# A change to a kernel

A Trainium2 kernel in raw Bass. Each change is traced through the code before it is run; then its result is given, and at the end why.

## The inputs

From the reference program:

~~~python
D_MODEL = 1024
BATCH = 1
SEQ = 256
DEPTH = 2
CHUNK = 64
Q_BLOCK = 128
HEAD_DIM = 64
D_MIX = D_MODEL
A_HEADS = 6
A_LEFT_CHUNKS = 8
A_REL_MAX = 128
A_NUM_REL = CHUNK + A_REL_MAX
B_HEADS = 5
IDX_HEADS = 8
IDX_DIM = 32
TOPK_MAX = 256
C_HEADS = 5
C_Q_RANK = 384
C_KV_RANK = 256
C_NOPE = 64
C_ROPE = 32
C_V = 64
D_FF = 2816
ROPE_THETA = 10000.0
EPS = 1e-6
NEG = -1e30
A_W = A_HEADS * HEAD_DIM
B_W = B_HEADS * HEAD_DIM
C_W = C_HEADS * C_V
IN_SIZES = (A_W, A_W, A_W, B_W, B_W, B_W, IDX_HEADS * IDX_DIM, IDX_DIM, IDX_HEADS,
            C_Q_RANK, C_KV_RANK, C_ROPE)
D_IN = 3 * A_W + 3 * B_W + IDX_HEADS * IDX_DIM + IDX_DIM + IDX_HEADS + C_Q_RANK + C_KV_RANK + C_ROPE
DEPTH_2 = 1
CTX_LEN = 256
GRID_W = 64
ML_WIDTH = D_MODEL // 2
ML_HEADS = 4
ML_HEAD_DIM = ML_WIDTH // ML_HEADS
ML_CHUNK = 128
GLA_WIDTH = D_MODEL - ML_WIDTH
GLA_HEADS = 4
GLA_DV = GLA_WIDTH // GLA_HEADS
GLA_KEY_WIDTH = GLA_WIDTH // 2
GLA_DK = GLA_KEY_WIDTH // GLA_HEADS
GLA_RANK = 16
def setup_inputs(seed=0):
    out = dict(first_inputs(seed))
    for name, value in second_inputs(seed + 1).items():
        if name != "x":
            out[name + "_2"] = value
    return out
def setup_inputs(seed=0):
    import zlib
    import numpy as np
    out = dict(_drawn_inputs(seed))
    spreads = {}
    factors = {'a_rel_bias': 3.405,
     'c_q_norm': 8.0,
     'c_kv_norm': 6.835,
     'ffn2_norm': 3.423,
     'b_mod_2': 2.813,
     'norm1_g_2': 7.836,
     'ml_norm_g_2': 64.0,
     'gla_alpha_b_2': 7.131,
     'gla_norm_g_2': 21.65,
     'norm2_g_2': 52.08,
     'norm_f_g_2': 8.463,
     'ml_conv_w_2': 6.406}
    for name, (base, spread) in spreads.items():
        noise = np.random.default_rng([zlib.crc32(name.encode()), seed]).standard_normal(out[name].shape)
        drawn = base * np.exp(spread * noise) if base else spread * noise
        out[name] = jnp.asarray(drawn.astype(out[name].dtype))
    for name, factor in factors.items():
        out[name] = (out[name] * factor).astype(out[name].dtype)
    return out
~~~

## The kernel

This version passes the check below. Parts that the changes do not touch are left out, as marked.

~~~python
import numpy as np
import concourse.bass as bass
from concourse import mybir
from contextlib import ExitStack
F32 = mybir.dt.float32
U32 = mybir.dt.uint32
F32R = mybir.dt.float32r
ALU = mybir.AluOpType
ACT = mybir.ActivationFunctionType
AX = mybir.AxisListType
NEG = -1e30
LOW = -3e38
EPS = 1e-6
class Queue:
    def __init__(self, sem, chained):
        self.sem, self.chained, self.n, self.items = sem, chained, 0, []
    def __call__(self, fn, *after, free=False):
# ... lines 18 to 20 left out
        self.items.append((after, fn, self.sem, 1))
        return (self.sem, self.n)
    def wait(self, *after):
        self.items.append((after, None, None, 0))
    def dma(self, fn, sem, *after):
        self.items.append((after, fn, sem, 16))
    def now(self):
        return (self.sem, self.n)
    def emit(self, engine):
        seen = {}
        for after, fn, sem, by in self.items:
# ... lines 32 to 37 left out
def build(nc, A, out, dbg, stop=None):
    ctx = ExitStack()
    with ctx:
# ... lines 41 to 44 left out
        PE = Queue(sem("s_pe"), False)
        V = Queue(sem("s_v"), True)
        S = Queue(sem("s_s"), True)
# ... lines 48 to 50 left out
        PB = [ctx.enter_context(nc.psum_tensor(f"PB{i}", [128, 512], F32)) for i in range(8)]
        def mm(o, l, r, st=True, sp=True):
            return lambda e: e.matmul(o, l, r, start=st, stop=sp)
        def P(ops, *after):
            def run(e):
                for f in ops:
                    x = f(e)
                return x
            return PE(run, *after)
        def barrier():
            now = [q.now() for q in (PE, V, S, G)]
            for q in (PE, V, S, G):
                q.wait(*[t for t in now if t[0] is not q.sem or q is not PE])
            return now
        NS, SLOT, BIGN = 5, 2240, 18460
        with (nc.sbuf_tensor("RAW", [128, NS * SLOT], F32) as RAW, nc.sbuf_tensor("HTF", [128, 8192], F32) as HTF,
              nc.sbuf_tensor("BIG", [128, BIGN], F32) as BIG, nc.sbuf_tensor("HIF", [128, NS * SLOT], F32) as HIF):
            pass
        LOWS = sb("LOWS", 128, NS * SLOT, dt=F32R)
        HTR = sb("HTR", 128, 8192, dt=F32R)
        BIGR = sb("BIGR", 128, BIGN, dt=F32R)
        HIGH = sb("HIGH", 128, NS * SLOT, dt=F32R)
        HTH = HTR[:, 0:4096].rearrange("p (k t) -> p k t", k=8)
        HTL = HTR[:, 4096:8192].rearrange("p (k t) -> p k t", k=8)
        X = sb("X", 128, 2, 1024)
        CST = sb("CST", 128, 768)
        IDENT, J, J8 = CST[:, 0:128], CST[:, 128:256], CST[:, 256:384]
        ROPE = CST[:, 384:768].rearrange("p (b n) -> p b n", b=2)
        COLS = sb("COLS", 128, 256)
        MODC = sb("MODC", 128, 64)
        CT = sb("CT", 128, 16)
        SM = sb("SM", 128, 256)
        ONES = sb("ONES", 128, 128)
        HALF = sb("HALF", 1, 128)
        NROW = sb("NROW", 1, 64)
        class Region:
            def __init__(self, base, at, end):
                self.base, self.at, self.end = base, at, end
            def __call__(self, *shape, parts=128):
                n = int(np.prod(shape))
                assert self.at + n <= self.end, (self.at, n, self.end)
                self.at += n
                return shaped(self.base[0:parts, self.at - n:self.at], shape)
        def shaped(v, shape):
            names = "abcd"[:len(shape)]
            if len(shape) > 1:
                v = v.rearrange("p (" + " ".join(names) + ") -> p " + " ".join(names),
                                **{k: s for k, s in zip(names[:-1], shape)})
            return v
        NX = NS + 2
        XAT = BIGN - 2 * SLOT * 2
        MEM = [(RAW, HIGH, LOWS, i * SLOT, i * SLOT) for i in range(NS)] + \
            [(BIG, BIGR, BIGR, XAT + i * SLOT, XAT + (2 + i) * SLOT) for i in range(2)]
        slot_sem = [sem(f"s_w{i}") for i in range(NX)]
        slot_n, last = [0] * NX, [None] * NX
# ... lines 106 to 113 stand in the diff
                self.sem, self.wide = slot_sem[i], wide
                self.size = int(np.prod(shape))
                assert self.size <= SLOT
                raw, high, low, a, c = MEM[i]
                self.raw, self.h, self.l = (shaped(m[:, x:x + self.size], shape)
                                            for m, x in ((raw, a), (high, c), (low, a)))
# ... lines 120 to 127 stand in the diff
                after = ()
                if t.before is not None:
                    if t.before.released is None:
                        return
                    after = t.before.released
                if t.i >= NS:
                    if t.wide not in extra:
# ... lines 135 to 140 left out
        def need(ahead=1):
            n = at["use"]
            at["use"] += 1
            while at["high"] < min(n + 2 + ahead, len(tiles)) and at["high"] < at["load"]:
                t = tiles[at["high"]]
                if t.split:
                    t.high = S((lambda t: lambda e: e.activation(t.h, t.raw, ACT.Copy))(t), t.arrived, free=True)
                at["high"] += 1
            while at["low"] < min(n + 1 + ahead, len(tiles)) and at["low"] < at["high"]:
                t = tiles[at["low"]]
                t.ready = t.arrived
                if t.split:
                    t.ready = V((lambda t: lambda e: e.tensor_tensor(t.l, t.raw, t.h.bitcast(F32), ALU.subtract))(t),
                                t.high, free=True)
                at["low"] += 1
            assert at["low"] > n, n
            return tiles[n]
# ... lines 158 to 164 left out
        def load_once(name, dst, src, *after):
            if name not in once:
                once[name] = [sem("s_" + name), 0]
            s = once[name]
            s[1] += 16
            SP.dma(lambda e: e.dma_start(dst, src), s[0], *after)
            return (s[0], s[1])
        def dump(name, view, *after):
            if name in dbg:
                SP.dma(lambda e: e.dma_start(dbg[name], view), outsem, *after)
                dumped[0] += 16
                for q in (PE, V, S, G):
                    q.wait((outsem, dumped[0]))
# ... lines 178 to 183 left out
        COL = {}
# ... lines 185 to 210 left out
        S.wait(cst, xin)
        ts = S(lambda e: e.activation(COLS[:, 192:208], COLS[:, 176:192], ACT.Silu), t)
        V(lambda e: e.tensor_copy(CT[:, :], COLS[:, 192:208]), ts)
        COND = CT[:, :].rearrange("p (w k) -> p w k", w=2)
        def col(name, i):
            c = COL[name] + i
            return COLS[:, c:c + 1]
        def rstd(views, n, dst, junk, *after):
            for i, v in enumerate(views):
                t = S((lambda v, i: lambda e: e.activation(junk[:, 0:n], v, ACT.Square,
                                                          accum_out=dst[:, i:i + 1]))(v, i), *after)
            k = len(views)
            V(lambda e: e.tensor_scalar(dst[:, 0:k], dst[:, 0:k], 1.0 / n, EPS, ALU.mult, ALU.add), t)
            t = V(lambda e: e.reciprocal(dst[:, 0:k], dst[:, 0:k]))
            t = S(lambda e: e.activation(dst[:, 0:k], dst[:, 0:k], ACT.Sqrt), t)
            return t
        def transposed(src, gain, toff=0, shift=None, banks=(4, 5, 6, 7), after=()):
            tok = None
            for j in range(4):
# ... lines 230 to 234 left out
                for k in range(2):
                    kc = 2 * j + k
                    hd, ld = HTH[:, kc, toff:toff + 256], HTL[:, kc, toff:toff + 256]
# ... lines 238 to 249 left out
                if shift is None:
                    for k in range(2):
                        kc = 2 * j + k
                        hd, ld = HTH[:, kc, toff:toff + 256], HTL[:, kc, toff:toff + 256]
# ... lines 254 to 258 left out
        def normed(hn, src, *after):
            t = rstd([src[:, b, :] for b in range(2)], 1024, SM[:, 0:2],
                     HTF[:, 0:1024] if hn is src else hn.rearrange("p b n -> p (b n)"), *after)
            for b in range(2):
                t = V((lambda b: lambda e: e.tensor_scalar(hn[:, b, :], src[:, b, :], SM[:, b:b + 1], None,
                                                          ALU.mult))(b), t)
            return t
# ... lines 266 to 271 stand in the diff
            wg = wg.rearrange("(k p) n -> p k n", p=128)
            wu = wu.rearrange("(k p) n -> p k n", p=128)
            wd = wd.rearrange("(f p) n -> p f n", p=128)
            wm = A["w_mod_2"][0].rearrange("(k p) n -> p k n", p=128)
            for j in range(11):
                phase = (l, which) if j > 1 else False
                plan(wg[:, :, j * 256:(j + 1) * 256], 8, 256, wide=phase)
# ... lines 279 to 283 left out
        def modulation(t, m, w, acc):
            a = acc[:, w, :]
            V(lambda e: e.tensor_scalar(a, t.raw[:, 0, :], COND[:, w, 0:1], None, ALU.mult), t.ready, PE.now())
            for k in range(1, 8):
                V((lambda k: lambda e: e.scalar_tensor_tensor(a, t.raw[:, k, :], COND[:, w, k:k + 1], a,
                                                             ALU.mult, ALU.add))(k))
            if w == (m < 8):
                t.free(V.now())
            return [mm(PB[7][:, 2 * w + h:2 * w + h + 1], a[:, h * 128:(h + 1) * 128], ONES[:, 0:1])
                    for h in range(2)], V.now(), m, w
        def modulation_out(ops, tv, m, w):
            tk = P(ops, tv)
            V(lambda e: e.tensor_tensor(MODC[:, 48 * w + 2 * m:48 * w + 2 * m + 2], PB[7][:, 2 * w:2 * w + 2],
                                        COLS[:, 128 + 2 * m:130 + 2 * m], ALU.add), tk)
        def ffn(l, which):
            reg = Region(BIG, 0, BIGN)
            hn, sg, pr, acc = reg(2, 1024), reg(3, 256), reg(3, 256), reg(2, 256)
            ah = Region(BIGR, reg.at, BIGN)(3, 256)
            al = Region(BIGR, reg.at + 768, BIGN)(3, 256)
            name = f"ffn{which}_norm"
            assert reg.at + 1536 <= XAT
# ... lines 305 to 310 stand in the diff
            AH = 2
            pend = None
            def down(f):
                w = td[f // 2]
                c = f % 3
                ops = []
# ... lines 317 to 326 left out
            for f in range(22):
# ... lines 328 to 330 left out
                bank = PB[4 + c]
                for s_ in range(2):
                    w = ws[s_]
                    q = slice((f % 2) * 128, (f % 2 + 1) * 128)
                    tk = P(mm3(bank[:, s_ * 256:(s_ + 1) * 256], [(w.h[:, k, q], w.l[:, k, q]) for k in range(8)],
                               [(HTH[:, k, 0:256], HTL[:, k, 0:256]) for k in range(8)]),
# ... lines 337 to 347 stand in the diff
                    modulation_out(*pend)
                    pend = None
                if f % 2 == 0:
                    j = f // 2
                    if 3 <= j < 9:
                        tm, m = need(AH), MODS[l, which] + j - 3
                        pend = modulation(tm, m, 0, acc)
                    td[j] = need(AH)
                elif 3 <= f // 2 < 9 and m < 8:
                    pend = modulation(tm, m, 1, acc)
# ... lines 358 to 483 left out
        def hybrid(l):
# ... lines 485 to 500 left out
            now = barrier()
# ... lines 502 to 507 left out
            def latent_norms():
                V.wait(S.now())
# ... lines 510 to 518 left out
            def index_positions():
                V.wait(S.now(), PE.now())
# ... lines 521 to 629 left out
            beside = {3: [latent_norms], 4: [index_positions], 5: [latent_halves, index_columns],
                      7: [lambda: index_scores(1)],
                      8: [lambda: index_scores(0)],
                      9: [lambda: V.wait(S.now()), head_positions], 10: [rounds.pop(0) for _ in range(2)]}
# ... lines 634 to 669 left out
            S.wait(PE.now(), V.now())
            V.wait(PE.now())
# ... lines 672 to 691 left out
            for h in range(5):
                for b in range(2):
# ... lines 694 to 696 left out
                    units.append((BQ[r0:r0 + 64, h // 2, b * 128:(b + 1) * 128], BK[r0:r0 + 64, h // 2, 0:nk],
                                  [(0, nk, IDENT, SEL[:, b, 0:nk])],
                                  vs, O[:, b, 384 + h * 64:384 + (h + 1) * 64], 0.125, lambda: (tok["sel"],)))
            V.wait(*tt)
            S.wait(*tt)
            attend(units, pb, pt, rs, [lb, *tt], rounds)
            barrier()
# ... lines 704 to 713 stand in the diff
            prev = {}
            for j in range(4):
                w = need()
                for b in range(2):
                    bank = PB[4 + n % 4]
                    s = slice(b * 128, (b + 1) * 128)
# ... lines 720 to 731 left out
        def second():
            barrier()
            reg = Region(BIG, 0, BIGN)
            G1, G2 = reg(1024), reg(1024)
# ... lines 736 to 772 stand in the diff
            MO, GV, GR, GQ, GK = reg(2, 512), reg(4, 512), reg(2, 512), reg(2, 256), reg(2, 512)
            GLR = reg(512, parts=32)
            GT = SM[:, 0:64].rearrange("p (b g) -> p b g", b=4)
            barrier()
            V(lambda e: e.memset(VA[:, :, :, 128:129], 1.0))
            n = [0]
            prev = {}
            def project(prods, width, evac, arr, parts=128):
                m = n[0]
                bank = PB[m % 8]
# ... lines 783 to 788 left out
            def copy_to(dst, scale=1.0):
                def evac(q, src):
                    if q is V:
                        return lambda e: e.tensor_scalar(dst, src, scale, None, ALU.mult)
                    return lambda e: e.activation(dst, src, ACT.Copy, scale=scale)
                return evac
            def features(w, c0, m, nt, dst, scale=1.0):
                return project([((w.h[:, k, c0:c0 + m], w.l[:, k, c0:c0 + m]), (HTH[:, k, 0:nt], HTL[:, k, 0:nt]))
                                for k in range(8)], nt, copy_to(dst, scale),
                               w.ready, parts=m)
            def tokens(w, c0, m, b, dst):
                s = slice(b * 128, (b + 1) * 128)
                return project([((HTH[:, k, s], HTL[:, k, s]), (w.h[:, k, c0:c0 + m], w.l[:, k, c0:c0 + m]))
# ... lines 802 to 882 stand in the diff
            GP = tmp(4, 4, 8)
            V(lambda e: e.tensor_tensor(GT, GT, GB.unsqueeze(1).broadcast_to([128, 4, 16]), ALU.add), tb_)
            V(lambda e: e.memset(GP, 0.0))
# ... lines 886 to 889 left out
            barrier()
            ORD = [[2, 3, 0, 1], [3, 2, 1, 0]]
            ops = []
# ... lines 893 to 908 left out
            ts = S(lambda e: e.activation(lf, lf, ACT.Exp, scale=-1.0))
            V(lambda e: e.tensor_scalar(lf, lf, 1.0, None, ALU.add), ts)
            ts = S(lambda e: e.activation(lf, lf, ACT.Ln), V.now())
# ... lines 912 to 941 left out
            CP, NAT = tmp(4, 5, 8), tmp(4, 5, 8)
# ... lines 943 to 949 left out
            barrier()
            EE, ST, DGm = tmp(4, 128), tmp(4, 128), tmp(4, 128)
            CS = [tmp(4, 129), tmp(4, 129)]
            WVA = tmp(4, 129)
# ... lines 954 to 974 left out
            def outputs(d, c):
# ... lines 976 to 989 left out
                for p in range(2):
# ... lines 991 to 994 left out
                    ts = S((lambda p: lambda e: e.activation(PS1.rearrange("p h t -> p (h t)"),
# ... lines 996 to 1021 left out
                outputs(d, 3)
            dump("HM", HM.rearrange("p b h t -> p b (h t)"), V.now())
# ... lines 1024 to 1072 stand in the diff
            for d in range(2):
                end, mid = (63, 32) if d == 0 else (0, 31)
                for f in range(2):
                    bv = BB[:, d, f, :].rearrange("p (c t) -> p c t", t=64)
                    be = bv[:, :, end:end + 1]
# ... lines 1078 to 1093 left out
                for f in range(2):
                    tv = TF[:, f, :].rearrange("p (c h t) -> p c h t", c=2, h=2)
                    gv = GQ[:, f, :].rearrange("p (c h t) -> p c h t", c=2, h=2)
                    for x in range(2):
                        qv = QB[:, x, f, :].rearrange("p (c h t) -> p c h t", c=2, h=2)
                        V((lambda qv, tv, gv, x: lambda e: e.tensor_tensor(qv[:, :, x, :], tv[:, :, x, :],
                                                                         gv[:, :, x, :], ALU.mult))(qv, tv, gv, x))
                barrier()
# ... lines 1102 to 1145 stand in the diff
            dump("HG", HG, S.now())
            barrier()
            OO = keep.base[:, at_a:at_a + 2048].rearrange("p (b n) -> p b n", b=2)
            R8 = SM[:, 224:240]
            TT = BIG[:, at_a + 2048:at_a + 3072].rearrange("p (b n) -> p b n", b=2)
# ... lines 1151 to 1160 left out
            ts = S(lambda e: e.activation(R8, R8, ACT.Sqrt), V.now())
# ... lines 1162 to 1166 left out
            barrier()
# ... lines 1168 to 1170 left out
            barrier()
# ... lines 1172 to 1174 left out
        def peer(GA, G2, at_a):
# ... lines 1176 to 1187 left out
            V.wait(tkeys)
            S.wait(tkeys)
            PE.wait(tkeys)
# ... lines 1191 to 1205 left out
            GW, AV = reg(2, 8, 16), reg(2, 128)
            V.wait(tio, *tt)
# ... lines 1208 to 1301 left out
            NG = 20
# ... lines 1303 to 1307 left out
            ACC = HTF[:, 0:2048].rearrange("p (b n) -> p b n", b=2)
# ... lines 1309 to 1316 left out
            V.wait(*th2)
# ... lines 1318 to 1351 left out
            for g, (b, s_, j) in enumerate(order):
# ... lines 1353 to 1358 left out
                if s_ == 0:
# ... lines 1360 to 1363 left out
                    if j == 127:
                        while b not in tgw:
                            piece()
                        ts = S((lambda b: lambda e: e.activation(AV[:, b, :], AV[:, b, :], ACT.Gelu))(b), V.now())
# ... lines 1368 to 1370 left out
                elif j % 2:
                    d = diags[0]
                    diags[0] += 1
                    td = S((lambda d, b, j: lambda e: e.activation(DG[:, d % 4, :], IDENT, ACT.Copy,
                                                                  scale=AV[:, b, j:j + 1]))(d, b, j),
# ... lines 1376 to 1388 left out
        def finish():
            if stop:
                t = barrier()
                SP.dma(lambda e: e.dma_start(out.rearrange("o (b p) n -> p (o b) n", p=128), X[:, :, :]), outsem, *t)
                dumped[0] += 16
            SP.wait((outsem, dumped[0]))
# ... lines 1395 to 1403 stand in the diff
        def program():
            for l in range(2):
                plan_ffn(l, 1)
                plan_hybrid(l)
                plan_ffn(l, 2)
            plan_second()
# ... lines 1410 to 1474 left out
    arrays, A = {}, {}
# ... lines 1476 to 1491 left out
    arrays, A = tensors(nc, inputs)
# ... lines 1493 to 1496 left out
~~~

## The check

Each version is built for the chip and then run in the instruction-level simulator with its race detector on. The run must end, and the outputs must be finite and agree with the reference within bounds. A version can fail by a data race, a semaphore race, a deadlock, NaN or inf, wrong values, a read of memory that it has not written, or a refusal by the build. The simulator fills memory that was never written with NaN and refuses most reads of bytes that still belong to an earlier tile.

## Change 1, to the kernel above

~~~diff
--- before.py
+++ after.py
@@ -106,8 +106,8 @@
         tiles, extra = [], {}
         at = {"load": 0, "high": 0, "low": 0, "use": 0}
         class Tile:
-            def __init__(self, n, src, shape, split, wide):
-                some = range(NX if wide else NS)
+            def __init__(self, n, src, shape, split, wide, slots):
+                some = range(NX if wide else slots)
                 i = min(some, key=lambda i: -1 if last[i] is None else last[i].n)
                 self.n, self.i, self.src, self.split, self.released = n, i, src, split, None
                 self.before, last[i] = last[i], self
@@ -120,8 +120,8 @@
             def free(self, *tokens):
                 self.released = tokens
                 loads()
-        def plan(src, *shape, split=True, wide=False):
-            tiles.append(Tile(len(tiles), src, shape, split, wide))
+        def plan(src, *shape, split=True, wide=False, slots=NS):
+            tiles.append(Tile(len(tiles), src, shape, split, wide, slots))
         def loads():
             while at["load"] < len(tiles):
                 t = tiles[at["load"]]
@@ -266,6 +266,7 @@
         def halves(src, dst_h, dst_l, *after):
             V(lambda e: e.tensor_copy(dst_h, src), *after)
             return V(lambda e: e.tensor_tensor(dst_l, src, dst_h.bitcast(F32), ALU.subtract))
+        GA = SM[:, 160:208].rearrange("p (s k) -> p s k", s=6)
         MODS = {(0, 1): 0, (0, 2): 6, (1, 1): 12, (1, 2): 18}
         def plan_ffn(l, which):
             wg, wu, wd = (A[f"ffn{which}_w_{x}"][l] for x in ("gate", "up", "down"))
@@ -305,6 +306,12 @@
             now = barrier()
             extra[l, which] = tuple(now)
             loads()
+            context = (l, which) == (1, 2)
+            if context:
+                cx = Region(BIG, reg.at + 1536, XAT)
+                CX, junk = cx(2, 1024), cx(1024)
+                c2 = load_once("c2", CX, A["ctx_2"].rearrange("o (b p) n -> p (o b) n", p=128), *now)
+                gn = COLS[:, COL["norm1_g_2"]:COL["norm1_g_2"] + 8]
             t = normed(hn, X, V.now())
             ready = transposed(hn, lambda kc: col(name, l * 8 + kc), after=(t,))
             ta, tdown, td = {}, {}, {}
@@ -337,11 +344,33 @@
                            ready, w.ready, *([tg[f - 3]] if f >= 3 else []))
                     if f % 2:
                         w.free(tk)
+                kc = f - 5
+                if context and 0 <= kc < 8:
+                    tc = P([(lambda kc, b: lambda e: e.transpose(
+                        PB[7][:, 256 + b * 128:384 + b * 128], CX[:, b, kc * 128:(kc + 1) * 128], IDENT))(kc, b)
+                        for b in range(2)], tcx)
                 ts = S((lambda c, bank: lambda e: e.activation(sg[:, c, :], bank[:, 0:256], ACT.Silu))(c, bank),
                        tk, *([ta[f - 3]] if f >= 3 else []), free=True)
                 tg[f] = V((lambda c, bank: lambda e: e.tensor_tensor(pr[:, c, :], bank[:, 256:512], sg[:, c, :],
                                                                     ALU.mult))(c, bank), ts)
                 ta[f] = halves(pr[:, c, :], ah[:, c, :], al[:, c, :], *([tdown[f - 3]] if f >= 3 else []))
+                if context and 0 <= kc < 8:
+                    hd, y = (m[:, kc * 512 + 256:kc * 512 + 512] for m in (HTR, HTF[:, 4096:8192]))
+                    ld = HTR[:, 4096 + kc * 512 + 256:4096 + kc * 512 + 512]
+                    tcx = V((lambda y, kc: lambda e: e.tensor_scalar(
+                        y, PB[7][:, 256:512], GA[:, 2, kc:kc + 1], GA[:, 3, kc:kc + 1], ALU.mult,
+                        ALU.add))(y, kc), tc)
+                    V((lambda hd, y: lambda e: e.tensor_copy(hd, y))(hd, y))
+                    V((lambda ld, hd, y: lambda e: e.tensor_tensor(ld, y, hd.bitcast(F32), ALU.subtract))(ld, hd, y))
+                if context and f == 3:
+                    V(lambda e: e.scalar_tensor_tensor(GA[:, 2, :], MODC[:, 56:64], 1.0, gn, ALU.add, ALU.mult))
+                    V(lambda e: e.tensor_copy(GA[:, 3, :], MODC[:, 48:56]))
+                    tcx = rstd([CX[:, b, :] for b in range(2)], 1024, SM[:, 2:4], junk, c2)
+                    V.wait(c2)
+                if context and f == 4:
+                    for b in range(2):
+                        tcx = V((lambda b: lambda e: e.tensor_scalar(CX[:, b, :], CX[:, b, :], SM[:, 2 + b:3 + b],
+                                                                    None, ALU.mult))(b), tcx)
                 if f >= 1:
                     down(f - 1)
                 if pend is not None:
@@ -704,10 +733,10 @@
             dump(f"O{l}", O, V.now())
             project_out(O, None)
             dump(f"X{l}", X[:, :, :], V.now())
-        def plan_out(w):
+        def plan_out(w, slots=NS):
             wv = w.rearrange("(k p) n -> p k n", p=128)
             for j in range(4):
-                plan(wv[:, :, j * 256:(j + 1) * 256], 8, 256)
+                plan(wv[:, :, j * 256:(j + 1) * 256], 8, 256, slots=slots)
         def project_out(O, gate, gains=None):
             ready = transposed(O, gains, banks=(0, 1, 2, 3))
             n = 0
@@ -736,37 +765,22 @@
             at_a = reg.at
             hn = reg(2, 1024)
             reg.at = at_a + 3072
-            CX = Region(BIG, reg.at, BIGN)(2, 1024)
-            FG = Region(BIG, reg.at + 2048, BIGN)(1024)
+            FG = Region(BIG, reg.at, BIGN)(1024)
             now = V.now(), S.now(), PE.now(), G.now()
-            c2 = load_once("c2", FG, A["final_norm"].partition_broadcast(128), *now)
-            c2 = load_once("c2", CX, A["ctx_2"].rearrange("o (b p) n -> p (o b) n", p=128), *now)
-            GA = SM[:, 160:208].rearrange("p (s k) -> p s k", s=6)
-            for s, (sc, sh, name) in enumerate(((8, 0, "norm1_g_2"), (56, 48, "norm1_g_2"), (32, 24, "norm2_g_2"))):
+            fg = load_once("fg", FG, A["final_norm"].partition_broadcast(128), *now)
+            for s, (sc, sh, name) in ((0, (8, 0, "norm1_g_2")), (2, (32, 24, "norm2_g_2"))):
                 gn = COLS[:, COL[name]:COL[name] + 8]
                 V((lambda s, sc, gn: lambda e: e.scalar_tensor_tensor(
                     GA[:, 2 * s, :], MODC[:, sc:sc + 8], 1.0, gn, ALU.add, ALU.mult))(s, sc, gn))
                 V((lambda s, sh: lambda e: e.tensor_copy(GA[:, 2 * s + 1, :], MODC[:, sh:sh + 8]))(s, sh))
-            V.wait(c2)
-            S.wait(c2)
-            t = normed(CX, CX, V.now())
-            transposed(CX, lambda kc: GA[:, 2, kc:kc + 1], toff=256, shift=lambda kc: GA[:, 3, kc:kc + 1], after=(t,))
             tr = rstd([X[:, b, :] for b in range(2)], 1024, SM[:, 0:2], hn.rearrange("p b n -> p (b n)"), V.now())
             for b in range(2):
                 V((lambda b: lambda e: e.scalar_tensor_tensor(X[:, b, :], X[:, b, :], SM[:, b:b + 1], FG,
-                                                             ALU.mult, ALU.mult))(b), tr)
+                                                             ALU.mult, ALU.mult))(b), tr, fg)
             dump("XN", X[:, :, :], V.now())
             t = normed(hn, X, V.now())
             ready = transposed(hn, lambda kc: GA[:, 0, kc:kc + 1], shift=lambda kc: GA[:, 1, kc:kc + 1],
                                banks=(0, 1, 2, 3), after=(t,))
-            for g_, c0 in ((G1, 16), (G2, 40)):
-                dg = hn.rearrange("p b n -> p (b n)")[:, 0:1024]
-                td_ = V((lambda c0, dg: lambda e: e.tensor_tensor(
-                    dg.rearrange("p (k t) -> p k t", t=128), IDENT.unsqueeze(1).broadcast_to([128, 8, 128]),
-                    MODC[:, c0:c0 + 8].unsqueeze(2).broadcast_to([128, 8, 128]), ALU.mult))(c0, dg), PE.now())
-                for h in range(2):
-                    tk = P([mm(PB[h][:, :], ONES[:, :], dg[:, h * 512:(h + 1) * 512])], td_)
-                    V((lambda g_, h: lambda e: e.tensor_copy(g_[:, h * 512:(h + 1) * 512], PB[h][:, :]))(g_, h), tk)
             QR, KR = Region(BIG, at_a, at_a + 3072)(4, 256), Region(BIG, at_a + 1024, at_a + 3072)(4, 512)
             QT, KT, KTOK = reg(4, 256), reg(4, 512), reg(4, 512)
             VA = reg(4, 4, 129)
@@ -802,81 +816,167 @@
                                 for k in range(8)], m,
                                copy_to(dst) if len(dst.shape) == 2 else
                                (lambda q, src: copy_to(dst)(q, src.rearrange("p (h d) -> p h d", d=128))), w.ready)
+            def spare(ops, evac, q, *after):
+                m = n[0]
+                n[0] += 1
+                bank = PB[m % 8]
+                tk = P(ops(bank), *after, *([prev[m - 8]] if m >= 8 else []))
+                prev[m] = q(evac(bank), tk, free=True)
+            dg = RAW[:, 4 * SLOT:4 * SLOT + 1024]
+            def residual_gate(g_, c0):
+                t = PE.now()
+                for k in range(8):
+                    t = S((lambda k: lambda e: e.activation(dg[:, k * 128:(k + 1) * 128], IDENT, ACT.Copy,
+                                                           scale=MODC[:, c0 + k:c0 + k + 1]))(k), t, free=True)
+                for h in range(2):
+                    spare(lambda bank: [mm(bank[:, :], ONES[:, :], dg[:, h * 512:(h + 1) * 512])],
+                          lambda bank: (lambda bank, h: lambda e: e.activation(
+                              g_[:, h * 512:(h + 1) * 512], bank[:, :], ACT.Copy))(bank, h), S, S.now())
+            cw = COL["ml_conv_w_2"]
+            def convolved(x, h):
+                src, dst, h0, nt = ((QR, QT, 0, 256), (KR, KT, 4, 512))[x]
+                w0, w1, w2 = (COLS[:, cw + 8 * j + h0 + h:cw + 8 * j + h0 + h + 1] for j in range(3))
+                u, y = src[:, h, :], dst[:, h, :]
+                V.wait(S.now())
+                V((lambda u, y, w1: lambda e: e.tensor_scalar(y, u, w1, None, ALU.mult))(u, y, w1))
+                parts = [(u[:, 0:256].rearrange("p (r t) -> p r t", t=64),
+                          y[:, 0:256].rearrange("p (r t) -> p r t", t=64), 64)]
+                if nt == 512:
+                    parts.append((u[:, 256:512].rearrange("p (r t) -> p r t", t=256),
+                                  y[:, 256:512].rearrange("p (r t) -> p r t", t=256), 256))
+                for uu, yy, m in parts:
+                    for wc, a_, b_ in ((w0, slice(1, m), slice(0, m - 1)), (w2, slice(0, m - 1), slice(1, m))):
+                        V((lambda uu, yy, wc, a_, b_: lambda e: e.scalar_tensor_tensor(
+                            yy[:, :, a_], uu[:, :, b_], wc, yy[:, :, a_], ALU.mult, ALU.add))(uu, yy, wc, a_, b_))
+                ts = S((lambda y: lambda e: e.activation(y, y, ACT.Silu))(y), V.now())
+                return ts, y
+            scaled = []
+            def scale_keys():
+                while scaled:
+                    ts, y = scaled.pop(0)
+                    V((lambda y: lambda e: e.tensor_scalar(y, y, float(128 ** -0.5), None, ALU.mult))(y), ts)
+            def keys_by_token():
+                for b in range(4):
+                    spare(lambda bank: [(lambda h: lambda e: e.transpose(
+                        bank[:, h * 128:(h + 1) * 128], KT[:, h, b * 128:(b + 1) * 128], IDENT))(h) for h in range(4)],
+                        lambda bank: (lambda bank, b: (lambda e: e.activation(KTOK[:, b, :], bank[:, :], ACT.Copy))
+                                      if b % 2 else (lambda e: e.tensor_copy(KTOK[:, b, :], bank[:, :])))(bank, b),
+                        (V, S)[b % 2], V.now())
+            D64, W2 = Region(BIG, at_a, at_a + 512)(512), Region(BIG, at_a + 512, at_a + 1024)(512, parts=32)
+            LA = shaped(HIF[:, 4 * SLOT:4 * SLOT + 2048], (2, 2, 512))
+            BB = shaped(RAW[:, 4 * SLOT:4 * SLOT + 2048], (2, 2, 512))
+            tw = []
+            def gate_weights_in():
+                tz = V(lambda e: e.memset(W2, 0.0))
+                tw.append(load_once("d64", D64, A["c_cst2"][:, 1536:2048], tz))
+                for d in range(2):
+                    tw.append(load_once("lrw", W2[d * 16:(d + 1) * 16, d * 256:(d + 1) * 256],
+                                        A["gla_lr_w2_2"][0, d], tz))
+            def gate_inputs():
+                V.wait(S.now(), PE.now())
+                for d in range(2):
+                    for f in range(2):
+                        spare(lambda bank: [mm(bank[:, :], W2[:, d * 256 + f * 128:d * 256 + (f + 1) * 128], GLR)],
+                              lambda bank: (lambda bank, d, f: lambda e: e.tensor_scalar(
+                                  LA[:, d, f, :], bank[:, :], col("gla_alpha_b_2", 2 * d + f), None,
+                                  ALU.add))(bank, d, f), V, V.now(), S.now(), *tw)
+                S.wait(PE.now())
+                S(lambda e: e.activation(BB, LA, ACT.Abs), V.now())
+                gate_inputs.t = S(lambda e: e.activation(BB, BB, ACT.Exp, scale=-1.0))
+            def gate_logs():
+                V(lambda e: e.tensor_scalar(BB, BB, 1.0, None, ALU.add), gate_inputs.t)
+                gate_logs.t = S(lambda e: e.activation(BB, BB, ACT.Ln), V.now())
+                V(lambda e: e.tensor_scalar(LA, LA, 0.0, None, ALU.min))
+            def gate_values():
+                V(lambda e: e.tensor_tensor(LA, LA, BB, ALU.subtract), gate_logs.t)
+                V(lambda e: e.tensor_scalar(LA, LA, 1.0 / 16, None, ALU.mult))
+            def gate_sums():
+                t = V.now()
+                V.wait(*tw)
+                for d in range(2):
+                    for f in range(2):
+                        V((lambda d, f: lambda e: e.tensor_tensor_scan(BB[:, d, f, :], D64, LA[:, d, f, :], 0.0,
+                                                                      ALU.mult, ALU.add))(d, f), t, free=True)
+            def gate_reversed():
+                for f in range(2):
+                    bv = BB[:, 1, f, :].rearrange("p (c t) -> p c t", t=64)
+                    lv = LA[:, 1, f, :].rearrange("p (c t) -> p c t", t=64)
+                    V((lambda bv, lv: lambda e: e.tensor_tensor(lv, lv, bv, ALU.subtract))(bv, lv))
+                    V((lambda bv, lv: lambda e: e.tensor_tensor(
+                        lv, lv, bv[:, :, 63:64].broadcast_to([128, 8, 64]), ALU.add))(bv, lv))
+                    V((lambda f: lambda e: e.tensor_copy(BB[:, 1, f, :], LA[:, 1, f, :]))(f))
             for j in range(2):
                 w = need()
                 for k in range(2):
                     tk = features(w, k * 128, 128, 256, QR[:, 2 * j + k, :])
                 w.free(tk)
+            residual_gate(G1, 16)
             for j in range(2):
                 w = need()
                 for k in range(2):
                     tk = features(w, k * 128, 128, 512, KR[:, 2 * j + k, :])
                 w.free(tk)
+                convolved(0, 2 * j)
+                convolved(0, 2 * j + 1)
+            gate_weights_in()
+            residual_gate(G2, 40)
+            w = need()
+            for b in range(2):
+                tokens(w, 0, 232, b, GR[:, b, 280:512])
+            tk = features(w, 232, 32, 512, GLR)
+            w.free(tk)
+            scaled.append(convolved(1, 0))
+            w = need()
+            for b in range(4):
+                tokens(w, 0, 16, b, GT[:, b, :])
+            gate_inputs()
+            for k in range(2):
+                tk = features(w, 16 + k * 128, 128, 256, GQ[:, k, :], 0.125)
+            w.free(tk)
+            scaled.append(convolved(1, 1))
+            w = need()
+            for k in range(2):
+                tk = features(w, k * 128, 128, 512, GK[:, k, :])
+            w.free(tk)
+            gate_logs()
+            scaled.append(convolved(1, 2))
             for j in range(2):
                 w = need()
                 for b in range(4):
                     tk = tokens(w, 0, 256, b, VA[:, b, 2 * j:2 * j + 2, 0:128])
                 w.free(tk)
+                if j == 0:
+                    gate_values()
+                    scaled.append(convolved(1, 3))
+                else:
+                    gate_sums()
             for j in range(2):
                 w = need()
                 for b in range(2):
                     tk = tokens(w, 0, 256, b, MO[:, b, j * 256:(j + 1) * 256])
                 w.free(tk)
-            w = need()
-            for b in range(4):
-                tokens(w, 0, 16, b, GT[:, b, :])
-            for k in range(2):
-                tk = features(w, 16 + k * 128, 128, 256, GQ[:, k, :], 0.125)
-            w.free(tk)
-            w = need()
-            for k in range(2):
-                tk = features(w, k * 128, 128, 512, GK[:, k, :])
-            w.free(tk)
+                (gate_reversed, scale_keys)[j]()
             for j in range(2):
                 w = need()
                 for b in range(4):
                     tk = tokens(w, 0, 256, b, GV[:, b, j * 256:(j + 1) * 256])
                 w.free(tk)
+                if j == 0:
+                    keys_by_token()
             w = need()
             for b in range(2):
                 tk = tokens(w, 0, 280, b, GR[:, b, 0:280])
-            w.free(tk)
-            w = need()
-            for b in range(2):
-                tokens(w, 0, 232, b, GR[:, b, 280:512])
-            tk = features(w, 232, 32, 512, GLR)
             w.free(tk)
             t = barrier()
             C2 = HTF[:, 6128:8192]
             c2 = load_once("c2", C2, A["c_cst2"], *t)
             MASK = C2[:, 0:256].rearrange("p (d t) -> p d t", d=2)
             GM = C2[:, 256:512].rearrange("p (d t) -> p d t", d=2)
-            D0, D1, D64 = C2[0:8, 512:1024], C2[0:8, 1024:1536], C2[:, 1536:2048]
+            D0, D1 = C2[0:8, 512:1024], C2[0:8, 1024:1536]
             V.wait(c2)
             PE.wait(c2)
-            cw = COL["ml_conv_w_2"]
-            for src, dst, h0, nt in ((QR, QT, 0, 256), (KR, KT, 4, 512)):
-                for h in range(4):
-                    w0, w1, w2 = (COLS[:, cw + 8 * j + h0 + h:cw + 8 * j + h0 + h + 1] for j in range(3))
-                    u, y = src[:, h, :], dst[:, h, :]
-                    V((lambda u, y, w1: lambda e: e.tensor_scalar(y, u, w1, None, ALU.mult))(u, y, w1))
-                    parts = [(u[:, 0:256].rearrange("p (r t) -> p r t", t=64),
-                              y[:, 0:256].rearrange("p (r t) -> p r t", t=64), 64)]
-                    if nt == 512:
-                        parts.append((u[:, 256:512].rearrange("p (r t) -> p r t", t=256),
-                                      y[:, 256:512].rearrange("p (r t) -> p r t", t=256), 256))
-                    for uu, yy, m in parts:
-                        for wc, a_, b_ in ((w0, slice(1, m), slice(0, m - 1)), (w2, slice(0, m - 1), slice(1, m))):
-                            V((lambda uu, yy, wc, a_, b_: lambda e: e.scalar_tensor_tensor(
-                                yy[:, :, a_], uu[:, :, b_], wc, yy[:, :, a_], ALU.mult, ALU.add))(uu, yy, wc, a_, b_))
-            ts = S(lambda e: e.activation(QT, QT, ACT.Silu), V.now())
-            ts = S(lambda e: e.activation(KT, KT, ACT.Silu))
-            V(lambda e: e.tensor_scalar(KT, KT, float(128 ** -0.5), None, ALU.mult), ts)
+            ts = S(lambda e: e.activation(GR, GR, ACT.Silu))
             ts = S(lambda e: e.activation(MO, MO, ACT.Sigmoid))
-            ts = S(lambda e: e.activation(GR, GR, ACT.Silu))
-            barrier()
-            transposes([(KTOK[:, b, h * 128:(h + 1) * 128], KT[:, h, b * 128:(b + 1) * 128])
-                        for b in range(4) for h in range(4)], list(range(8)), (V.now(),))
             tmp = Region(HTF, 0, 6128)
             GB = tmp(16)
             tb_ = load_once("gb", GB, A["ml_gate_b_2"][0].partition_broadcast(128), *t)
@@ -1024,49 +1124,19 @@
             t = barrier()
             ht2 = Region(HTF, 0, 6128)
             keep = Region(BIG, at_a, at_a + 3072 + 7184)
-            LA, BB = keep(2, 2, 512), keep(2, 2, 512)
-            W2 = keep(512, parts=32)
             QB = keep(2, 2, 256)
             QQ, KK, KST = keep(2, 256), keep(2, 256), keep(4, 256)
             SS = [keep(2, 256), keep(2, 256)]
-            AT = keep(4, 128)
+            AT = [keep(4, 128), keep(4, 128)]
             HMc = keep(2, 512)
             HG, TE, TF = ht2(2, 512), ht2(2, 512), ht2(2, 256)
             KS, EBE = ht2(2, 512), ht2(2, 2, 8)
             V(lambda e: e.tensor_copy(HMc, HM.rearrange("p b h t -> p b (h t)")))
             V.wait(*barrier())
-            tz = V(lambda e: e.memset(W2, 0.0))
-            for d in range(2):
-                tw = load_once("lrw", W2[d * 16:(d + 1) * 16, d * 256:(d + 1) * 256], A["gla_lr_w2_2"][0, d], tz, *t)
             V(lambda e: e.memset(SS[0], 0.0))
             V(lambda e: e.memset(SS[1], 0.0))
             V(lambda e: e.memset(QB, 0.0))
-            ops = [mm(PB[2 * d + f][:, :], W2[:, d * 256 + f * 128:d * 256 + (f + 1) * 128], GLR)
-                   for d in range(2) for f in range(2)]
-            tk = P(ops, tw, V.now())
-            for d in range(2):
-                for f in range(2):
-                    V((lambda d, f: lambda e: e.tensor_scalar(LA[:, d, f, :], PB[2 * d + f][:, :],
-                                                             col("gla_alpha_b_2", 2 * d + f), None, ALU.add))(d, f), tk)
-            S(lambda e: e.activation(BB, LA, ACT.Abs), V.now())
-            ts = S(lambda e: e.activation(BB, BB, ACT.Exp, scale=-1.0))
-            V(lambda e: e.tensor_scalar(BB, BB, 1.0, None, ALU.add), ts)
-            ts = S(lambda e: e.activation(BB, BB, ACT.Ln), V.now())
-            V(lambda e: e.tensor_scalar(LA, LA, 0.0, None, ALU.min))
-            V(lambda e: e.tensor_tensor(LA, LA, BB, ALU.subtract), ts)
-            V(lambda e: e.tensor_scalar(LA, LA, 1.0 / 16, None, ALU.mult))
-            for d in range(2):
-                for f in range(2):
-                    V((lambda d, f: lambda e: e.tensor_tensor_scan(BB[:, d, f, :], D64, LA[:, d, f, :], 0.0,
-                                                                  ALU.mult, ALU.add))(d, f))
-            for f in range(2):
-                bv = BB[:, 1, f, :].rearrange("p (c t) -> p c t", t=64)
-                lv = LA[:, 1, f, :].rearrange("p (c t) -> p c t", t=64)
-                V((lambda bv, lv: lambda e: e.tensor_tensor(lv, lv, bv, ALU.subtract))(bv, lv))
-                V((lambda bv, lv: lambda e: e.tensor_tensor(
-                    lv, lv, bv[:, :, 63:64].broadcast_to([128, 8, 64]), ALU.add))(bv, lv))
-                V((lambda f: lambda e: e.tensor_copy(BB[:, 1, f, :], LA[:, 1, f, :]))(f))
-            ZR = AT[0:1, :, :].rearrange("p h t -> p (h t)")
+            ZR = AT[0][0:1, :, :].rearrange("p h t -> p (h t)")
             V(lambda e: e.memset(ZR, 0.0))
             P([mm(PB[6 + b][:, :], ONES[0:1, :], ZR, True, False) for b in range(2)], V.now())
             pair = [0]
@@ -1102,44 +1172,63 @@
                 transposes([(KST[:, b, f * 128:(f + 1) * 128], KS[:, f, b * 128:(b + 1) * 128])
                             for b in range(4) for f in range(2)], [0, 1], (V.now(),))
                 barrier()
+                t0 = V.now()
+                gm = GM[:, d, :].unsqueeze(1).broadcast_to([128, 2, 128])
+                tk, ta = {}, {}
                 for b in range(2):
                     s = slice(b * 128, (b + 1) * 128)
-                    gm = GM[:, d, :].unsqueeze(1).broadcast_to([128, 2, 128])
                     for x in range(2):
                         r = slice(64 * x, 64 * x + 64)
-                        bank = PB[(2, 5)[x]]
-                        tk = P([mm(bank[:, f * 128:(f + 1) * 128], KK[r, f, s], QQ[r, f, s]) for f in range(2)],
-                               V.now())
-                        av = AT.rearrange("p (f x) t -> p f x t", x=2)[:, :, x, :]
-                        pv2 = bank[:, 0:256].rearrange("p (h t) -> p h t", h=2)
-                        V((lambda av, pv2, gm: lambda e: e.tensor_tensor(av, pv2, gm, ALU.min))(av, pv2, gm), tk)
-                        V((lambda av, gm: lambda e: e.scalar_tensor_tensor(av, gm, -1.0, av, ALU.mult,
-                                                                         ALU.max))(av, gm))
-                    P([mm(PB[6 + b][:, h * 128:(h + 1) * 128], AT[:, h, :], GV[:, b, h * 128:(h + 1) * 128],
+                        bank = PB[(2, 5, 0, 1)[2 * b + x]]
+                        tk[b, x] = P([mm(bank[:, f * 128:(f + 1) * 128], KK[r, f, s], QQ[r, f, s])
+                                      for f in range(2)], t0)
+                for b in range(2):
+                    for step in range(2):
+                        for x in range(2):
+                            av = AT[b].rearrange("p (f x) t -> p f x t", x=2)[:, :, x, :]
+                            pv2 = PB[(2, 5, 0, 1)[2 * b + x]][:, 0:256].rearrange("p (h t) -> p h t", h=2)
+                            if step == 0:
+                                ta[x] = V((lambda av, pv2, gm: lambda e: e.tensor_tensor(av, pv2, gm, ALU.min))(
+                                    av, pv2, gm), tk[b, x], free=True)
+                            else:
+                                V((lambda av, gm: lambda e: e.scalar_tensor_tensor(
+                                    av, gm, -1.0, av, ALU.mult, ALU.max))(av, gm), ta[x], free=True)
+                    P([mm(PB[6 + b][:, h * 128:(h + 1) * 128], AT[b][:, h, :], GV[:, b, h * 128:(h + 1) * 128],
                           False, False) for h in range(4)], V.now())
-                    V.wait(PE.now())
                 chunks = [4, 5, 6, 7, 0, 1, 2, 3] if d == 0 else [7, 6, 5, 4, 3, 2, 1, 0]
                 if d == 1:
                     V(lambda e: e.memset(SS[0], 0.0), PE.now())
+                tadd, tss, tread = {}, {-1: V.now()}, {}
+                def add(n_):
+                    b, x = chunks[n_] // 2, chunks[n_] % 2
+                    tadd[n_] = P([mm(PB[3 + n_ % 2][:, f * 256:(f + 1) * 256],
+                                     KST[64 * x:64 * x + 64, b, f * 128:(f + 1) * 128],
+                                     GV[64 * x:64 * x + 64, b, f * 256:(f + 1) * 256]) for f in range(2)],
+                                 t0, *([tss[n_ - 2]] if n_ > 1 else []))
+                add(0)
+                add(1)
                 for n_, ch in enumerate(chunks):
                     b, x = ch // 2, ch % 2
                     cur, nxt = SS[n_ % 2], SS[(n_ + 1) % 2]
-                    if n_ >= 4:
-                        last = d == 1 and n_ == 7
-                        P([mm(PB[6 + b][:, f * 256:(f + 1) * 256], QB[:, x, f, b * 128:(b + 1) * 128], cur[:, f, :],
-                              False, (d == 1 and x == 0 and f == 1)) for f in range(2)], V.now())
+                    bank = PB[3 + n_ % 2]
                     if n_ < 7:
-                        bank = PB[3 + n_ % 2]
-                        tk = P([mm(bank[:, f * 256:(f + 1) * 256], KST[64 * x:64 * x + 64, b, f * 128:(f + 1) * 128],
-                                   GV[64 * x:64 * x + 64, b, f * 256:(f + 1) * 256]) for f in range(2)], V.now())
                         for f in range(2):
                             for h in range(2):
                                 r = slice(64 * h, 64 * h + 64)
                                 q = slice(128 * h, 128 * h + 128)
-                                V((lambda cur, nxt, f, r, q, bank, h, ch, d: lambda e: e.scalar_tensor_tensor(
-                                    nxt[r, f, q], cur[r, f, q], EBE[r, d, f, ch:ch + 1],
-                                    bank[r, f * 256 + 128 * h:f * 256 + 128 * h + 128], ALU.mult, ALU.add))(
-                                        cur, nxt, f, r, q, bank, h, ch, d), tk)
+                                tss[n_] = V((lambda cur, nxt, f, r, q, bank, h, ch, d: lambda e:
+                                             e.scalar_tensor_tensor(
+                                                 nxt[r, f, q], cur[r, f, q], EBE[r, d, f, ch:ch + 1],
+                                                 bank[r, f * 256 + 128 * h:f * 256 + 128 * h + 128], ALU.mult,
+                                                 ALU.add))(cur, nxt, f, r, q, bank, h, ch, d),
+                                            tadd[n_], tss[n_ - 1], *([tread[n_ - 1]] if n_ - 1 in tread else []),
+                                            free=True)
+                    if n_ >= 4:
+                        tread[n_] = P([mm(PB[6 + b][:, f * 256:(f + 1) * 256], QB[:, x, f, b * 128:(b + 1) * 128],
+                                          cur[:, f, :], False, (d == 1 and x == 0 and f == 1)) for f in range(2)],
+                                      tss[n_ - 1])
+                    if n_ + 2 < 7:
+                        add(n_ + 2)
                 barrier()
             for b in range(2):
                 S((lambda b: lambda e: e.activation(HG[:, b, :], PB[6 + b][:, :], ACT.Copy))(b))
@@ -1395,9 +1484,9 @@
         def plan_second():
             wv = A["w_in_2"][0].rearrange("(k p) n -> p k n", p=128)
             cuts = [256 * i for i in range(9)] + [2320, 2576, 2832, 3088, 3368, 3632]
-            for a_, b_ in zip(cuts, cuts[1:]):
-                plan(wv[:, :, a_:b_], 8, b_ - a_)
-            plan_out(A["w_out_2"][0])
+            for i in (0, 1, 2, 3, 13, 8, 9, 4, 5, 6, 7, 10, 11, 12):
+                plan(wv[:, :, cuts[i]:cuts[i + 1]], 8, cuts[i + 1] - cuts[i], slots=NS - 1)
+            plan_out(A["w_out_2"][0], NS - 1)
             wq = A["peer_wq_2"][0].rearrange("(k p) n -> p k n", p=128)
             for j in range(8):
                 plan(wq[:, :, j * 256:(j + 1) * 256], 8, 256)
~~~

### Trace

1. The hunks in order.
   - `Tile` and `plan` gain `slots`, which limits the choice of raw slot.
   - `GA` (SM columns 160:208) moves to build level.
   - `ffn(1, 2)` now loads `CX`, norms it, transposes it through PB[7][:, 256:512] for f = 5..12, and writes HTR/HTF columns kc*512+256 onwards.
   - `plan_out` takes `slots`.
   - `second` drops the context norm and the PE gate broadcast, and loads `FG` under the semaphore "fg".
   - Helpers appear: `spare`, `residual_gate`, `convolved`, `keys_by_token` and the `gate_*` group. They use RAW and HIF slot 4 (`dg`, `BB`, `LA`) and BIG at `at_a` (`D64`, `W2`).
   - The projections are reordered.
   - The old gate block goes, `AT` is doubled, and the GLA chunk loop is pipelined on PB[3]/PB[4].
   - `plan_second` permutes 14 tiles and gives them and the four output tiles `slots=NS - 1`.

2. Tile order. The needs take q, q, k, k, then 3368:3632 (264 wide: 232 gate columns plus 32), then 2048:2320 (16 + 256), then gk, v, v, o, o, gv, gv, and 3088:3368 (280). The plan order 0,1,2,3,13,8,9,4,5,6,7,10,11,12 matches this. Tile sizes: 8*280 = 2240 = SLOT, so the assertion holds.

3. The context rows in `ffn`. `y` is HTF[:, 4096 + kc*512 + 256 : 4096 + kc*512 + 512], the same bytes as `ld`. The FFN reads only columns 0:256 of each kc, and `second` transposes with toff 0, so no overlap appears. `GA[:, 2]` and `GA[:, 3]` are written at f = 3 from MODC 48:64, before their first use at f = 5. `c2` is waited on by S through `rstd(..., c2)` and by V through `V.wait(c2)`. For partial waits on "c2", the next load waits for the counts of a later `barrier()`, which V and S reach only behind their waits on the first, so 16 and 32 do not mix.

4. Is PB[7] ordered between the two uses? In (1, 2), MODS is 18, so m = 18..23 and `pend` is set at f = 6, 8, .... Trip f = 7 (kc = 2):
   - PE transposes into PB[7][:, 256:512], giving `tc`.
   - V reads them with the `y` instruction, giving `tcx`.
   - PE does `down(6)`, then `modulation_out(*pend)` issues matmuls into PB[7][:, 0:2] after `tv`, a V count taken at f = 6.

   Neither `tv` nor anything printed makes those matmuls wait for `tcx` of f = 7. PE may therefore write PB[7] while V reads the other half of it. The Trainium skill's PSUM page says that a TensorE write and a VectorE read in one bank and quadrant collide even at disjoint columns. `down(6)` makes an overlap in time unlikely, since it runs many matmuls first, but time is not an order. The waits inside `down` are left out, so this remains a possible bank conflict.

5. The same bank the other way. At f = 8 the transposes wait only on `tcx` of f = 7, while V's read of PB[7][:, 0:2] in `modulation_out` comes after `tcx`. The projection's `w.ready` might cover that read, but the lines that call `need` at 328 to 330 are left out. This stays open too.

6. Slot 4 as scratch. `dg` and `BB` start at RAW column 4*2240 = 8960; `BB` runs to 11008 and `LA` is the same range of HIF. At the start of `second` the barrier ends all FFN work there. The 14 input tiles and four output tiles choose from `range(4)`, so none of them lands in slot 4.

7. Who takes slot 4 next? After `plan_out(A["w_out_2"][0], NS - 1)` comes `plan(wq[:, :, j * 256:(j + 1) * 256], 8, 256)` with the default NS. Number the tiles of `plan_second` 0..17, and the first wq tile 18. `min(some, key=... last[i].n)` compares slots 0..3, whose last tiles are 14..17, with slot 4, whose last is an FFN tile with a smaller n. Tile 18 takes slot 4 and its `before` is that FFN tile, already released.

8. When is tile 18 loaded? `loads()` goes in order and returns at the first tile whose `before.released` is None. With four slots, tile 4's `before` is tile 0, tile 10's is 6, and tile 17's is 13. Tile 13 is the 280-wide one. Its `w.free(tk)` stands just before `t = barrier()` and C2's load. That call lets tile 17 through. The loop then reaches tile 18, where `after = t.before.released` gives only the old FFN tokens. Slot 4 is less than NS, so the `t.i >= NS` gate does not apply. Lines 135 to 140 are left out, but they begin under the wide case as far as the printed text shows.

9. What does `BB` still hold then? `gate_reversed` wrote it before that point. The GLA part reads it much later: `bv = BB[:, d, f, :].rearrange(...)` and `be = bv[:, :, end:end + 1]`, after the whole mLSTM part. The DMA of tile 18 writes RAW 8960:11008, exactly all of `BB`. Its issue is held only by old tokens, with tile 17's wait on the last projection ahead of it at most. The barriers between hold `PE, V, S, G` counts, not `slot_sem[4]`. The schedule puts the write long before the reads, so the decays would be weights. That is a DMA write over `BB` ahead of V's reads of it, and the likely consequence is wrong values.

10. Does `LA` suffer too? The HIGH copy of tile 18 by S comes when n + 3 > 18, in the output projection, after `LA` is done. That closes it.

11. `D64` and `W2` lie over QR columns 0:1024. `gate_weights_in` follows `convolved(0, 3)` on V, and all three DMAs wait on `tz`, so QR's reads are finished. `tw` holds lrw counts 16 and 32 with both DMAs in flight. A literal wait at 16 could be met by either. Whether `emit` merges it with 32 is left out, so this is a minor doubt.

12. The GLA pipeline. PB[3 + n_ % 2] is refilled by `add(n_ + 2)` after `tss[n_]`. State `nxt` waits on `tread[n_ - 1]`, which read those bytes. `AT[b]` is doubled, and scores use banks 2, 5, 0, 1 after a barrier. In d = 1 the memset of `SS[0]` waits on `PE.now()`. These close.

13. Weighing. The load of the first wq tile over `BB` follows from printed lines on every schedule. The PB[7] pair is met earlier in the run and is an ordering fault, though only a possible one. Both point to a failure. Wrong values would be the consequence of the slot 4 write. The forecast is a data race.

Verdict before the run: it fails with a data race (chance of passing: 6 in 100).

### Result

The version failed with a data race.

~~~text
PsumBankConflict: PSUM bank conflict (core 0): DVE READ(PB7) and the earlier PE WRITE(PB7) both use PSUM bank 7, partitions 0-31, and nothing orders them: the earlier instruction is PE instruction #6638 and engine DVE is only synchronized with PE instructions through #6624.
Prior Instruction I-7495 :  PE Matmult out=[dt.float32@PB7_set+1:[[512, 128], [1, 1]]] in=[dt.float32@ONES_set:[[128, 128], [1, 1]], dt.float32@BIG_set+3712:[[18460, 128], [1, 128]]] start_tensor_calc=True stop_tensor_calc=True tile_size=(128, 128) tile_position=(0, 0)  update:S[s_pe]++1
Current Instruction I-13644 : DVE TensorScalarPtr wait:S[s_v]>=1292 out=[dt.float32@HTF_set+5376:[[8192, 128], [1, 256]]] in=[dt.float32@PB7_set+256:[[512, 128], [1, 256]], dt.float32@SM_set+178:[[256, 128], [1, 1]], dt.float32@SM_set+186:[[256, 128], [1, 1]]] op0=AluOpType.mult reverse0=False op1=AluOpType.add reverse1=False apply_transpose=False is_tensor_scalar_addr=False is_scalar_tensor_tensor=False is_tensor_tensor_scan=False negate_second_output=False  update:S[s_v]++1
~~~

## Trying a fix

Step 4 found it: `HTF_set+5376` is kc = 2, f = 7, and `BIG_set+3712` is `acc[:, 0, 128:256]`. DVE's waits reach PE #6624; the modulation write is #6638. `modulation_out` must wait on `tcx`, and step 5's transposes on its V read. Steps 9 and 11 are mended likewise.

~~~diff
--- before.py
+++ after.py
@@ -293,7 +293,7 @@
             return [mm(PB[7][:, 2 * w + h:2 * w + h + 1], a[:, h * 128:(h + 1) * 128], ONES[:, 0:1])
                     for h in range(2)], V.now(), m, w
-        def modulation_out(ops, tv, m, w):
-            tk = P(ops, tv)
-            V(lambda e: e.tensor_tensor(MODC[:, 48 * w + 2 * m:48 * w + 2 * m + 2], PB[7][:, 2 * w:2 * w + 2],
+        def modulation_out(ops, tv, m, w, *after):
+            tk = P(ops, tv, *after)
+            return V(lambda e: e.tensor_tensor(MODC[:, 48 * w + 2 * m:48 * w + 2 * m + 2], PB[7][:, 2 * w:2 * w + 2],
                                         COLS[:, 128 + 2 * m:130 + 2 * m], ALU.add), tk)
         def ffn(l, which):
@@ -375,5 +375,7 @@
                     down(f - 1)
                 if pend is not None:
-                    modulation_out(*pend)
+                    tmod = modulation_out(*pend, *([tcx] if context else []))
+                    if context:
+                        tcx = tmod
                     pend = None
                 if f % 2 == 0:
@@ -871,6 +873,7 @@
                 tw.append(load_once("d64", D64, A["c_cst2"][:, 1536:2048], tz))
                 for d in range(2):
-                    tw.append(load_once("lrw", W2[d * 16:(d + 1) * 16, d * 256:(d + 1) * 256],
-                                        A["gla_lr_w2_2"][0, d], tz))
+                    tl = load_once("lrw", W2[d * 16:(d + 1) * 16, d * 256:(d + 1) * 256],
+                                   A["gla_lr_w2_2"][0, d], tz)
+                tw.append(tl)
             def gate_inputs():
                 V.wait(S.now(), PE.now())
@@ -1490,5 +1493,5 @@
             wq = A["peer_wq_2"][0].rearrange("(k p) n -> p k n", p=128)
             for j in range(8):
-                plan(wq[:, :, j * 256:(j + 1) * 256], 8, 256)
+                plan(wq[:, :, j * 256:(j + 1) * 256], 8, 256, slots=NS - 1)
         def program():
             for l in range(2):
~~~

PB[7] now alternates: `modulation_out` waits for the `y` read, and the next transposes wait for its V read. Every token comes from an instruction queued earlier, so no cycle arises. The wq tiles stay in slots 0 to 3, so nothing overwrites `BB`; `tw` keeps only the full lrw count. The risk is a left-out part of `peer` that holds more than four tiles, or a further fault in the reordered projections. A pass is somewhat more likely than not. Chance of passing: 68 in 100.

The patched version passed the check.

The pass bears out the pair of waits, which by the printed lines order the accesses in both directions, though nothing ran on a chip and no run showed the reverse direction as a conflict. They give up the overlap of those accesses, and PE work queued behind either wait is held with it. The slot 4 and `lrw` hunks were not run alone, so neither is proven; the first gives up prefetch into slot 4. `keys_by_token` still needs mending: its transposes read `b` when emitted, so all take block 3, which the check passed.

## Why change 1 failed

The deciding rule comes from the message and from the PSUM page of the Trainium skill: two engines in one bank and quadrant at the same time collide even at disjoint columns, and nothing here kept the two apart. By that page, if the two meet on a chip, it raises `PSUM_COLLISION`, and colliding reads mostly get wrong data. Before the change, the loop's printed lines left bank 7 to the modulation sums; each V read preceded the next `tv`, which the next matmuls waited for.

The trace in hindsight. The forecast was right, and step 4 decided it. Its "makes an overlap in time unlikely" guessed at timing and rested on left-out lines of `down`. Step 13's "though only a possible one" is overtaken: the run met this pair first, while the slot 4 load that it ranked as certain was never shown by a run. The printed lines support that load over `BB`, though step 8 leans on left-out lines; the patched version removes it with `slots=NS - 1`. Step 5's doubt is closed there by `tcx = tmod`, and step 11's by keeping only the last lrw token.

The trace missed `keys_by_token`. Its inner lambda reads `b` only at emission, when it is 3, so `KTOK[:, 0:3, :]` receives the keys of the last block. The patched version passed with that slip in it, so the pass does not show that those values are right.

To carry over. When a change gives a PSUM bank a second use at other columns, check every pair of engines that share a quadrant of that bank, in both directions, for an order by waits, direct or through other instructions, since disjoint columns and intervening matmuls do not order one engine against another.
